# A change to a kernel

A Trainium2 kernel in raw Bass. Each change is traced through the code before it is run; then its result is given, and at the end why.

## The inputs

From the reference program:

~~~python
D_MODEL = 1024
BATCH = 1
SEQ = 1024
DEPTH = 2
GRID_W = 64
CTX_LEN = 256
HEAD_DIM = 64
A_HEADS = (3 * D_MODEL) // (8 * HEAD_DIM)
A_WIDTH = A_HEADS * HEAD_DIM
B_WIDTH = D_MODEL // 4
HYENA_ORDER = 2
C_HEADS = (3 * D_MODEL) // (8 * HEAD_DIM)
C_KV_HEADS = 2
C_WIDTH = C_HEADS * HEAD_DIM
C_KV_WIDTH = C_KV_HEADS * HEAD_DIM
MIX_WIDTH = A_WIDTH + B_WIDTH + C_WIDTH
SPLIT_SIZES = (A_WIDTH, A_WIDTH, A_WIDTH, A_WIDTH, (HYENA_ORDER + 1) * B_WIDTH, B_WIDTH, C_WIDTH, C_KV_WIDTH, C_KV_WIDTH, C_WIDTH)
IN_WIDTH = 4 * A_WIDTH + (HYENA_ORDER + 2) * B_WIDTH + 2 * C_WIDTH + 2 * C_KV_WIDTH
NA_KH = 8
NA_KW = 16
WINDOW = 128
C_BLOCK = 128
ROPE_BASE = 10000.0
HY_EMB = 33
HY_BANDS = (HY_EMB - 1) // 2
HY_FILTER_WIDTH = 64
HY_SHORT = 3
HY_FAST_DECAY = 0.3
HY_SLOW_DECAY = 1.5
HY_TARGET = 1e-2
RMS_EPS = 1e-6
NEG_INF = -1e30
kernel_name = 'hybrid_natten_hyena_swa_prefix_block'
_drawn_inputs = setup_inputs
def setup_inputs(seed: int = 0) -> dict:
    key = jax.random.key(seed)
    ks = jax.random.split(key, 22)
    f32 = jnp.float32
    def nrm(k, shape, s):
        return s * jax.random.normal(k, shape, f32)
    return {
        'x': nrm(ks[0], (BATCH, SEQ, D_MODEL), 1.0),
        'c': nrm(ks[1], (BATCH, D_MODEL), 1.0),
        'ctx': nrm(ks[2], (BATCH, CTX_LEN, D_MODEL), 1.0),
        'c_ctx': nrm(ks[3], (D_MODEL,), 1.0),
        'norm_g': 1.0 + nrm(ks[4], (DEPTH, D_MODEL), 0.02),
        'w_ada': nrm(ks[5], (DEPTH, D_MODEL, 3 * D_MODEL), 0.5 * D_MODEL ** -0.5),
        'b_ada': nrm(ks[6], (DEPTH, 3 * D_MODEL), 0.01),
        'w_in': nrm(ks[7], (DEPTH, D_MODEL, IN_WIDTH), D_MODEL ** -0.5),
        'w_out': nrm(ks[8], (DEPTH, MIX_WIDTH, D_MODEL), MIX_WIDTH ** -0.5),
        'na_rpb': nrm(ks[9], (DEPTH, A_HEADS, 2 * NA_KH - 1, 2 * NA_KW - 1), 0.1),
        'hy_conv_w': nrm(ks[10], (DEPTH, HY_SHORT, (HYENA_ORDER + 1) * B_WIDTH), HY_SHORT ** -0.5),
        'hy_conv_b': nrm(ks[11], (DEPTH, (HYENA_ORDER + 1) * B_WIDTH), 0.01),
        'hy_w1': nrm(ks[12], (DEPTH, HY_EMB, HY_FILTER_WIDTH), 1.0),
        'hy_b1': nrm(ks[13], (DEPTH, HY_FILTER_WIDTH), 0.1),
        'hy_freq1': 1.0 + nrm(ks[14], (DEPTH, HY_FILTER_WIDTH), 0.01),
        'hy_w2': nrm(ks[15], (DEPTH, HY_FILTER_WIDTH, HY_FILTER_WIDTH), HY_FILTER_WIDTH ** -0.5),
        'hy_b2': nrm(ks[16], (DEPTH, HY_FILTER_WIDTH), 0.1),
        'hy_freq2': 1.0 + nrm(ks[17], (DEPTH, HY_FILTER_WIDTH), 0.01),
        'hy_w3': nrm(ks[18], (DEPTH, HY_FILTER_WIDTH, 2 * HYENA_ORDER * B_WIDTH), HY_FILTER_WIDTH ** -0.5),
        'hy_d': nrm(ks[19], (DEPTH, HYENA_ORDER, B_WIDTH), 0.3),
        'sink': nrm(ks[20], (DEPTH, C_HEADS), 1.0),
        'final_g': 1.0 + nrm(ks[21], (D_MODEL,), 0.02),
    }
def setup_inputs(seed=0):
    import zlib
    import numpy as np
    out = dict(_drawn_inputs(seed))
    spreads = {}
    factors = {'ctx': 3.101,
     'norm_g': 4.897,
     'b_ada': 3.219,
     'na_rpb': 53.8,
     'hy_conv_b': 5.076,
     'hy_freq1': 2.859,
     'hy_freq2': 8.0,
     'sink': 8.0,
     'final_g': 7.619}
    for name, (base, spread) in spreads.items():
        noise = np.random.default_rng([zlib.crc32(name.encode()), seed]).standard_normal(out[name].shape)
        drawn = base * np.exp(spread * noise) if base else spread * noise
        out[name] = jnp.asarray(drawn.astype(out[name].dtype))
    for name, factor in factors.items():
        out[name] = (out[name] * factor).astype(out[name].dtype)
    return out
~~~

## The kernel

This version passes the check below. Parts that the changes do not touch are left out, as marked.

~~~python
import math
from contextlib import ExitStack
import numpy as np
import concourse.bass as bass
from concourse import mybir
F32 = mybir.dt.float32
ALU = mybir.AluOpType
ACT = mybir.ActivationFunctionType
P = 128
D = 1024
KC = D // P
SEQ, CTX = 1024, 256
TOK = SEQ + CTX
NT, NTC = SEQ // P, CTX // P
DEPTH = 2
GRID = 64
CH = 256
HD = 64
QSCALE = HD ** -0.5
EPS = 1e-6
NEG = -1e30
# ... lines 22 to 33 stand in the diff
NS_MAIN, NS_CTX = 9, 3
DFT_START = [0, 2, 4, 7, 10, 13, 16, 19, 22]
N_DFT = 25
SQ5, C1, S1 = math.sqrt(0.5), math.cos(math.pi / 8), math.sin(math.pi / 8)
TWO_PI_A, TWO_PI_B = 6.28125, 0.0019340515136718750
# ... lines 39 to 51 left out
def rope_tables():
    pos = np.arange(SEQ)
    row, col = pos // GRID, pos % GRID
# ... lines 55 to 62 left out
def attention_masks():
# ... lines 64 to 68 left out
    rows = np.zeros((P, 10, GRID), np.float32)
# ... lines 70 to 77 left out
def filter_tables(L):
# ... lines 79 to 88 left out
    late = dec[back]
    late[0] = 0.0
    both = np.concatenate([dec, late], 0).reshape(2 * L // P, P, CH)
    return feats, both.transpose(1, 0, 2).astype(np.float32)
def build(nc, A):
    ctx = ExitStack()
    with ctx:
        def sb(name, shape):
            return ctx.enter_context(nc.sbuf_tensor(name, shape, F32))
        act_t = sb("act_t", [P, KC, TOK])
        mix = sb("mix", [P, KC, TOK])
        ring = sb("ring", [P, RING, KC, P])
        R_SIZE = 26000
        region = sb("region", [P, R_SIZE])
        ident = sb("ident", [P, P])
        ones = sb("ones", [P, P])
        condT = sb("condT", [P, KC, 2])
        silu_c = sb("silu_c", [P, KC, 2])
        norm_g = sb("norm_g", [P, DEPTH + 1, KC])
        b_ada = sb("b_ada", [P, DEPTH, N_ADA])
        ada = sb("ada", [P, DEPTH, N_ADA, 2])
# ... lines 110 to 113 left out
        ps = ctx.enter_context(nc.psum_tensor("ps", [P, 8, 512], F32))
        def view(start, *shape):
            n = int(np.prod(shape))
            assert start + n <= R_SIZE, (start, shape)
            v = region[:, start:start + n]
            if len(shape) == 2:
                v = v.rearrange("p (a b) -> p a b", b=shape[1])
# ... lines 121 to 127 stand in the diff
        decay = view(4608, 2 * NT, CH)
        z_tm = view(9216, NT + NTC, CH)
        x1_tm = view(11776, NT + NTC, CH)
        dft_f = view(14336, N_DFT, P)
        dft_i = view(17536, N_DFT, P)
        PAD = TOK + 4
# ... lines 134 to 163 left out
        g_in = view(15616, 2, TOK)
        x_in = view(0, 2, TOK)
        fin = view(2560, 2, SEQ)
        def sem(name):
            return ctx.enter_context(nc.semaphore(name))
# ... lines 169 to 175 stand in the diff
        sq_ready = [sem(f"sq_ready{l}") for l in range(DEPTH + 1)]
        sq_used = [sem(f"sq_used{l}") for l in range(DEPTH + 1)]
        ms_ready, std_ready = sem("ms_ready"), sem("std_ready")
        ada_ready, scaled, h_ready = sem("ada_ready"), per_layer("scaled"), per_layer("h_ready")
        pads_set, dft_in, pc_ready, conv_ready = sem("pads_set"), per_layer("dft_in"), per_layer("pc_ready"), per_layer("conv_ready")
# ... lines 181 to 187 left out
        yt_ready, yt_mm, yt_taken, hyena_done = (per_layer(x) for x in ("yt_ready", "yt_mm", "yt_taken", "hyena_done"))
        v_mm, v_taken, rope_in, rope_done = (per_layer(x) for x in ("v_mm", "v_taken", "rope_in", "rope_done"))
        masks_in, traw_in, qst_zero = per_layer("masks_in"), per_layer("traw_in"), sem("qst_zero")
        qst_ready, s_ready, neg_ready, p_ready = sem("qst_ready"), sem("s_ready"), sem("neg_ready"), sem("p_ready")
        es_ready, pt_ready, pt_dve, pt_act = sem("es_ready"), sem("pt_ready"), sem("pt_dve"), sem("pt_act")
        o_ready, on_ready, ot_ready, ot_taken = sem("o_ready"), sem("on_ready"), sem("ot_ready"), sem("ot_taken")
        unit_step = sem("unit_step")
        g_mm, g_taken, mix_gated = (per_layer(x) for x in ("g_mm", "g_taken", "mix_gated"))
        g_stored = [[sem(f"g_stored{l}_{b}") for b in range(2)] for l in L2]
        g_in_in = [[sem(f"g_in_in{l}_{b}") for b in range(2)] for l in L2]
        xin_in = [[sem(f"xin_in{l}_{b}") for b in range(2)] for l in L2]
        x_stored, fin_ready = sem("x_stored"), sem("fin_ready")
        fin_out = [sem(f"fin_out{b}") for b in range(2)]
        vec_step = sem("vec_step")
# ... lines 202 to 204 left out
        class Steps:
            def __init__(self, eng):
                self.eng, self.open, self.at = eng, {}, {}
            def __call__(self, ins, sem=None):
                s = vec_step if sem is None else sem
                self.at[s.name] = self.at.get(s.name, 0) + 1
                ins.then_inc(s, 1)
                self.open[s.name] = (s, self.at[s.name])
            def join(self):
                for s, n in self.open.values():
                    self.eng.wait_ge(s, n)
# ... lines 216 to 221 stand in the diff
        def taken_before(l, stage):
            return l * TAKEN + dict(pb=0, q=N_PB, k=N_PB + N_Q, out=TAKEN - N_OUT, end=TAKEN)[stage]
        def gate_parts(l):
            return [(b, t, w) for b in range(N_G) for t, w in groups(ntok(l))]
        def done_at(l, stage):
            return STREAM_AT[l, stage]
# ... lines 228 to 250 left out
        before, counted = {}, [0, 0, 0]
# ... lines 252 to 258 left out
        def chunks(sec, ji):
            _, first, n = sec[4][ji]
            return [(i * P, NT + i) for i in range(NTC)] + [(CTX + i * P, first + i) for i in range(n)]
        block = ctx.enter_context(nc.Block())
        @block.sync
# ... lines 264 to 270 stand in the diff
                                 A["weights"][bass.ds(i * RING + s, 1)].rearrange("a p f -> (a p) f")
                                 ).then_inc(slot_in[s], 16)
# ... lines 273 to 284 stand in the diff
                for b in range(2):
                    g.memset(pc_in[:, b, 0:1], 0.0).then_inc(pads_set, 1)
                    g.memset(pc_in[:, b, SEQ + 1:SEQ + 3], 0.0).then_inc(pads_set, 1)
                    g.memset(pc_in[:, b, PAD - 1:PAD], 0.0).then_inc(pads_set, 1)
                pool.dma_start(dft_f, A["dft_f"]).then_inc(dft_in[l], 16)
                pool.dma_start(dft_i, A["dft_i"]).then_inc(dft_in[l], 16)
                pool.wait_ge(conv_ready[l], N_PB)
                pool.wait_ge(tp_ready[l], 4 * len(time_tiles(l)))
                pool.dma_start(w3f, A["w3"][l, 0]).then_inc(fl_in[l], 16)
                pool.dma_start(w3r, A["w3"][l, 1]).then_inc(fl_in[l], 16)
                pool.dma_start(w12, A["w12"][l]).then_inc(fl_in[l], 16)
                conv_n = x_n = 0
                for ji, (isctx, o, ns, nt) in enumerate(jobs(l)):
                    nm = "_ctx" if isctx else ""
                    if o == 0:
                        if isctx:
                            pool.wait_ge(yt_ready[l], 1)
                        pool.dma_start(feats[0:66, 0:nt * P], A["feats" + nm]).then_inc(fl_in[l], 16)
                    if ji:
                        pool.wait_ge(x_taken[l], x_n)
                    pool.dma_start(decay[:, 0:2 * nt], A["decay" + nm]).then_inc(dec_in[l], 16)
                    pool.dma_start(d_row[0:1], A["hy_d"][l, o:o + 1]).then_inc(drow_in[l], 16)
# ... lines 307 to 315 left out
                pool.wait_ge(hyena_done[l], 1)
                pool.dma_start(rope_cs, A["rope"]).then_inc(rope_in[l], 16)
# ... lines 318 to 335 left out
                pool.wait_ge(mix_gated[l], 1)
                for m in range(KC):
                    if m >= 2:
                        pool.wait_ge(block_taken, taken_before(l, "out") + m - 1)
                    pool.dma_start(x_in[:, m % 2], A["x_mid" if l else "x_blocks"][m]).then_inc(xin_in[l][m % 2], 16)
                    if l == 0 and m >= 1:
                        pool.wait_ge(block_taken, taken_before(l, "out") + m)
                        pool.dma_start(A["x_mid"][m - 1], act_t[:, m - 1]).then_inc(x_stored, 16)
                if l == 0:
                    pool.wait_ge(block_taken, taken_before(l, "end"))
                    pool.dma_start(A["x_mid"][KC - 1], act_t[:, KC - 1]).then_inc(x_stored, 16)
            for m in range(KC):
                pool.wait_ge(fin_ready, m + 1)
                pool.dma_start(A["out"][m], fin[:, m % 2]).then_inc(fin_out[m % 2], 16)
# ... lines 350 to 352 left out
        def _(pe):
            mm, tr = nc.tensor.matmul, nc.tensor.transpose
            at = [0]
            def over_blocks(n, emit):
                done = 0
                while done < n:
                    turns, base = (n - done) // RING, at[0] // RING
                    if at[0] % RING == 0 and turns >= 2:
                        with pe.Fori(0, turns) as i:
                            for s in range(RING):
                                pe.wait_ge(slot_in[s], (i + (base + 1)) * 16)
                                emit(i * RING + (done + s), s)
                        done += turns * RING
                        at[0] += turns * RING
                    else:
                        s = at[0] % RING
                        pe.wait_ge(slot_in[s], 16 * (base + 1))
# ... lines 370 to 391 stand in the diff
                    mm(out[:, 0:CH], mats[:, m0], spec[:, slot, 0], start=True, stop=True)
                    return mm(out[:, CH:], mats[:, m0 + 1], spec[:, slot, 0], start=True, stop=True)
                if slot < 2:
                    mm(out[:, 0:CH], mats[:, m0], spec[:, slot, 0], start=True, stop=False)
                    return mm(out[:, 0:CH], mats[:, m0 + 1], spec[:, slot, 1], start=False, stop=True)
                plus, minus = (m0 + 2, m0 + 1) if inverse else (m0 + 1, m0 + 2)
                mm(out, mats[:, m0], spec[:, slot].rearrange("p a c -> p (a c)"), start=True, stop=False,
                   skip_group_check=True)
                mm(out[:, 0:CH], mats[:, plus], spec[:, slot, 1], start=False, stop=False, skip_group_check=True)
                return mm(out[:, CH:], mats[:, minus], spec[:, slot, 0], start=False, stop=True, skip_group_check=True)
            def hyena(l, fill):
                net = taps = bf = xn = wn = 0
                for ji, (isctx, o, ns, nt) in enumerate(jobs(l)):
                    if o == 0:
                        pe.wait_ge(fl_in[l], 16 * (4 + isctx))
                        pe.wait_ge(block_taken, taken_before(l, "q"))
                        for gi, (t, w) in enumerate(groups(nt * P)):
                            last = mm(ps[:, gi, 0:w], w12[0:66, 0], feats[0:66, t:t + w], start=True, stop=True)
                        last.then_inc(mlp_mm[l], 1)
                        pe.wait_ge(hid_ready[l], net + 1)
                        for gi, (t, w) in enumerate(groups(nt * P)):
                            last = mm(ps[:, 2 + gi, 0:w], w12[:, 1], mlp[2][:, t:t + w], start=True, stop=True)
                        last.then_inc(mlp_mm[l], 1)
# ... lines 415 to 418 left out
                    for i in range(nt):
                        if taps >= 2:
                            pe.wait_ge(tap_ready[l], taps - 1)
                        for e in range(2):
                            t = 2 * i + e
                            last = mm(ps[:, 4 + taps % 2, e * CH:(e + 1) * CH], hid[:, (t % nt) * P:(t % nt + 1) * P],
# ... lines 425 to 454 left out
                    if o == 1:
                        pe.wait_ge(yt_ready[l], 1 + isctx)
                        for gi, (b, t0, w) in enumerate(back_tiles(isctx)):
                            if gi >= 2 or isctx:
                                pe.wait_ge(yt_taken[l], 4 * isctx + gi - 1 if gi >= 2 else 4)
                            for e in range(w):
                                last = tr(ps[:, 4 + gi % 2, e * P:(e + 1) * P], z_tm[:, t0 + e, b * P:(b + 1) * P], ident[:])
                            last.then_inc(yt_mm[l], 1)
            def attention(l, sec):
                name, _, kb, vcol, tiles = sec
                base, _, _ = before[l, name]
                nu = 2 * len(tiles)
                with pe.Fori(0, 3) as pr:
# ... lines 468 to 472 left out
                    def scores(k):
                        ji, par = divmod(k, 2)
                        _, first, n = tiles[ji]
# ... lines 476 to 479 left out
                        bank, q = 2 * (k % 2), q_st[:, ji % 2, par]
# ... lines 481 to 486 left out
                    def transpose_p(k):
# ... lines 488 to 493 left out
                        for c, (col, _) in enumerate(cs):
                            bank, at_col = (4, c) if c < half else (5, c - half)
                            last = tr(ps[:, bank, at_col * P:(at_col + 1) * P], p_sb[:, k % 2, col:col + P], ident[:])
                        last.then_inc(pt_ready, 1)
                    def times_v(k):
# ... lines 499 to 504 left out
                        for c, (_, t) in enumerate(cs):
                            v = v_tm[:, t, bass.ds(pr * P + par * HD, HD)] if kb is None else \
                                v_tm[:, t, vcol + par * HD:vcol + (par + 1) * HD]
                            last = mm(ps[:, 6 + ji % 2, par * HD:(par + 1) * HD], pt_sb[:, k % 2, c * P:(c + 1) * P], v,
                                      start=(c == 0), stop=(c == len(cs) - 1))
                        last.then_inc(o_ready, 1)
                    def half_of(_):
                        return pr * (nu // 2) + base // 2
                    def transpose_o(w):
                        pe.wait_ge(on_ready, u0 + (2 * w + 2))
                        tr(ps[:, 6 + w % 2, P:2 * P], o_sb[:, w % 2], ident[:]).then_inc(ot_ready, 1)
                    scores(0)
                    scores(1)
                    for k in range(nu):
                        transpose_p(k)
                        if k + 2 < nu:
                            scores(k + 2)
                        times_v(k)
# ... lines 523 to 533 stand in the diff
                    for _ in range(min(n, len(parts) - done[0])):
                        c = done[0]
                        b, t, w = parts[c]
                        s = at[0] % RING
                        if t == 0:
                            pe.wait_ge(slot_in[s], 16 * (at[0] // RING + 1))
                        if c >= 2:
                            pe.wait_ge(g_taken[l], c - 1)
                        for k in range(KC):
                            last = mm(ps[:, 6 + c % 2, 0:w], ring[:, s, k], act_t[:, k, t:t + w],
                                      start=(k == 0), stop=(k == KC - 1))
                        done[0] += 1
                        if t + w == ntok(l):
                            last.then_inc(block_done, 1)
                            at[0] += 1
# ... lines 549 to 564 stand in the diff
                    for gi, (t0, w) in enumerate(time_tiles(l)):
                        c = b * len(time_tiles(l)) + gi
                        if c >= 2:
                            pe.wait_ge(tp_taken[l], c - 1)
                        for t in range(t0, t0 + w):
                            col = 1 + t * P + (2 if t >= NT else 0)
                            last = tr(ps[:, 6 + c % 2, (t - t0) * P:(t - t0 + 1) * P], pc_out[:, b % 2, col:col + P], ident[:])
                        last.then_inc(tp_ready[l], 1)
                emit = project(act_t, n, taken_before(l, "pb"))
                def pb_block(idx, s):
                    emit(idx, s)
                    if 1 <= idx <= 4:
                        to_time(idx - 1)
                for b in range(N_PB):
                    s = at[0] % RING
                    pe.wait_ge(slot_in[s], 16 * (at[0] // RING + 1))
                    pb_block(b, s)
                    at[0] += 1
                pe.wait_ge(tp_taken[l], 4 * len(time_tiles(l)))
# ... lines 584 to 602 stand in the diff
                    for k in range(KC):
                        w = ring[:, slots[k // 2]].rearrange("p k m -> p (k m)")[:, (k % 2) * 512:(k % 2) * 512 + 512]
                        last = mm(ps[:, 6 + t % 2], act_t[:, k, t * P:(t + 1) * P], w, start=(k == 0), stop=(k == KC - 1))
                        if t == NT + NTC - 1 and k % 2:
                            last.then_inc(block_done, 1)
                    if t < NT + NTC - 1:
                        last.then_inc(v_mm[l], 1)
                at[0] += N_V
                pe.wait_ge(v_taken[l], NT + NTC)
                pe.wait_ge(rope_done[l], 1)
# ... lines 613 to 634 stand in the diff
                nu = 2 * len(tiles)
                with act.Fori(0, 3) as pr:
                    u0 = pr * nu + base
                    def exps(k):
                        n = CTX + tiles[k // 2][2] * P
# ... lines 640 to 647 left out
                    def take_pt(k):
# ... lines 649 to 653 left out
                        fn(pt_sb[:, k % 2, half * P:cs * P], ps[:, 5, 0:(cs - half) * P], ACT.Copy).then_inc(pt_act, 1)
# ... lines 655 to 659 left out
            def gate_filler(l):
                parts, done = gate_parts(l), [0]
                def fill(n):
                    for _ in range(min(n, len(parts) - done[0])):
                        c = done[0]
                        b, t, w = parts[c]
                        if t + w == ntok(l):
                            act.wait_ge(block_done, done_at(l, "g") + b + 1)
# ... lines 668 to 671 left out
                        elif l:
                            act.wait_ge(g_stored[0][c], 16 * (len(gate_parts(0)) // 2))
                        fn(g_st[:, c % 2, 0:w], ps[:, 6 + c % 2, 0:w], ACT.Silu).then_inc(g_taken[l], 1)
                        act.wait_ge(g_taken[l], c + 1)
                        if l and c == 0:
                            act.wait_ge(mix_gated[0], N_G)
# ... lines 678 to 692 stand in the diff
                        fn(act_t[:, k, t0:t1], act_t[:, k, t0:t1], ACT.Identity,
                           bias=ada[:, l, k, c:c + 1]).then_inc(h_ready[l], 1)
                act.wait_ge(pads_set, 6 * (l + 1))
                def pad_block(b):
                    act.wait_ge(block_done, done_at(l, "pb") + b + 1)
                    if b >= 2:
                        act.wait_ge(conv_ready[l], b - 1)
                    src = ps[:, 3 * (b % 2):3 * (b % 2) + 3].rearrange("p a b -> p (a b)")
                    fn(pc_in[:, b % 2, 1:1 + SEQ], src[:, 0:SEQ], ACT.Copy).then_inc(pc_ready[l], 1)
                    if l == 0:
                        fn(pc_in[:, b % 2, SEQ + 3:SEQ + 3 + CTX], src[:, SEQ:TOK], ACT.Copy).then_inc(pc_ready[l], 1)
                def take_tiles(b):
                    dst = z_tm if b < 2 else x1_tm
# ... lines 706 to 717 left out
                for ji, (isctx, o, ns, nt) in enumerate(jobs(l)):
                    at_taps, at_signal, at_slot, at_end = fills(l, isctx)
                    if o == 0:
                        for layer in range(2):
                            act.wait_ge(arg_ready[l], net + 1)
                            dst = mlp[2] if layer == 0 else hid
                            fn(dst[:, 0:nt * P], mlp[0][:, 0:nt * P], ACT.Sin).then_inc(hid_ready[l], 1)
                            net += 1
                    for i in range(nt):
# ... lines 727 to 729 left out
                        fn(sq_t(i), room[:, 2 * i:2 * i + 2].rearrange("p a b -> p (a b)"), ACT.Square).then_inc(tsq_ready[l], 1)
                    taps += nt
                    act.wait_ge(en_ready[l], ji + 1)
                    fn(k_rt, k_rt, ACT.Sqrt).then_inc(rt_ready[l], 1)
# ... lines 734 to 744 left out
                fill(len(gate_parts(l)))
                for t in range(NT + NTC):
                    if t < NT + NTC - 1:
                        act.wait_ge(v_mm[l], t + 1)
                    else:
                        act.wait_ge(block_done, done_at(l, "v") + N_V)
# ... lines 751 to 757 stand in the diff
            v = nc.vector
            step = Steps(dve)
            def tt(out, a, op, b, sem=None):
                step(v.tensor_tensor(out, a, b, op), sem)
            def stt(out, a, c, op, b, sem=None):
                step(v.scalar_tensor_tensor(out=out, in0=a, scalar=c, in1=b, op0=ALU.mult, op1=op), sem)
            def mul(out, a, c, sem=None):
                step(v.tensor_scalar(out, a, c, None, ALU.mult), sem)
# ... lines 766 to 775 stand in the diff
                a, k = mlp[0][:, 0:n], mlp[1][:, 0:n]
                step(v.tensor_scalar(a, src, b, f, add, mult))
                step.join()
                step(v.tensor_scalar(k, a, 1.0 / (2 * math.pi), ROUND, mult, add))
# ... lines 780 to 894 left out
            def hyena(l):
# ... lines 896 to 898 left out
                for ji, (isctx, o, ns, nt) in enumerate(jobs(l)):
# ... lines 900 to 981 left out
                    else:
                        step(v.memset(stat_h[:, 0:1], 0.0), yt_ready[l])
                        for gi, (b, t0, w) in enumerate(back_tiles(isctx)):
                            dve.wait_ge(yt_mm[l], back_n + 1)
                            dst = mix[:, b, t0 * P:(t0 + w) * P]
                            tt(dst, dst, mult, ps[:, 4 + gi % 2, 0:w * P], yt_taken[l])
                            back_n += 1
# ... lines 989 to 998 stand in the diff
                for blk in [mix[:, MIX_C + i, 0:SEQ] for i in range(3)] + [k_fm[:, N_K - 1, 0:SEQ]]:
                    step(v.stream_shuffle(rope_t[:, 0], blk, [i ^ 16 for i in range(32)]))
                    step.join()
                    tt(rope_t[:, 1], rope_t[:, 0], mult, rope_cs[:, 1])
                    tt(blk, blk, mult, rope_cs[:, 0])
# ... lines 1004 to 1008 left out
            def attention(l, sec):
                name, qb, kb, _, tiles = sec
                base, sinks, steps = before[l, name]
# ... lines 1012 to 1014 left out
                per = steps_of(name, nu)
                with dve.Fori(0, 3) as pr:
# ... lines 1017 to 1022 left out
                    def join():
                        dve.wait_ge(unit_step, pr * per + (steps + own[0]))
                    def q_block(j):
                        return mix[:, bass.ds(pr + qb, 1), j * P:(j + 1) * P].rearrange("p a b -> p (a b)")
                    def stage_q(w):
# ... lines 1028 to 1030 left out
                        for par in range(2):
                            src = mix[64 * par:64 * par + 64, bass.ds(pr + qb, 1), j * P:(j + 1) * P]
                            v.tensor_scalar(q_st[64 * par:64 * par + 64, w % 2, par], src.rearrange("p a b -> p (a b)"),
                                            QSCALE, None, mult).then_inc(qst_ready, 1)
                    def softmax_in(k):
                        j, first, n = tiles[k // 2]
# ... lines 1037 to 1042 left out
                        bank = 2 * (k % 2)
# ... lines 1044 to 1047 left out
                        if n:
# ... lines 1049 to 1053 left out
                            src = ps[:, bank:bank + 2].rearrange("p a b -> p (a b)")[:, 0:n * P]
# ... lines 1055 to 1067 left out
                    def divide(w):
# ... lines 1069 to 1080 left out
                        for par in range(2):
                            v.tensor_scalar(o_sb[:, w % 2, par * HD:(par + 1) * HD], ps[:, 6 + w % 2, par * HD:(par + 1) * HD],
                                            stat[:, 18 + par:19 + par], None, mult).then_inc(on_ready, 1)
                    def take_o(w):
                        dve.wait_ge(ot_ready, w0 + (w + 1))
                        v.tensor_scalar(q_block(tiles[w][0]), ps[:, 6 + w % 2, P:2 * P], 1.0, None, mult).then_inc(ot_taken, 1)
# ... lines 1087 to 1106 left out
                            take_o(k // 2 - 1)
                    divide(nw - 1)
                    take_o(nw - 1)
                    assert own[0] == per, (name, own[0], per)
            bf = None
# ... lines 1112 to 1119 stand in the diff
                if l:
                    dve.wait_ge(x_stored, 16 * KC)
                for k in range(KC):
                    for c, (t0, t1) in enumerate(((0, SEQ), (SEQ, TOK))):
                        stt(act_t[:, k, t0:t1], act_t[:, k, t0:t1], mod_a[:, k, c:c + 1], mult, rstd[:, t0:t1], scaled[l])
# ... lines 1125 to 1127 left out
                for b in range(N_PB):
# ... lines 1129 to 1137 left out
                    if b < 4:
                        stt(y[:, 1:1 + w], x[:, 2:2 + w], cw[2], add, y[:, 1:1 + w], conv_ready[l])
                    else:
                        if l == 0:
                            stt(mix[:, b - 4, SEQ:TOK], x[:, SEQ + 4:SEQ + 4 + CTX], cw[2], add, y[:, SEQ + 3:SEQ + 3 + CTX])
# ... lines 1143 to 1157 stand in the diff
                dve.wait_ge(traw_in[l], 16 * 12)
                dve.wait_ge(qst_zero, l + 1)
                for sec in sections(l):
                    attention(l, sec)
                for m in range(N_G):
# ... lines 1163 to 1165 left out
                for m in range(KC):
                    dve.wait_ge(block_done, done_at(l, "out") + m + 1)
                    dve.wait_ge(xin_in[l][m % 2], 16 * (m // 2 + 1))
                    src = ps[:, 3 * (m % 2):3 * (m % 2) + 3].rearrange("p a b -> p (a b)")
                    if l == 0:
                        stt(act_t[:, m, SEQ:TOK], src[:, SEQ:TOK], ada[:, l, 2 * KC + m, 1:2], add, x_in[:, m % 2, SEQ:TOK])
                    v.scalar_tensor_tensor(out=act_t[:, m, 0:SEQ], in0=src[:, 0:SEQ], scalar=ada[:, l, 2 * KC + m, 0:1],
                                           in1=x_in[:, m % 2, 0:SEQ], op0=mult, op1=add).then_inc(block_taken, 1)
# ... lines 1174 to 1179 left out
def lay_out(i):
    f = np.float32
    i = {k: np.asarray(v, f) for k, v in i.items()}
    o = {}
    blocks = lambda w, cols: [w[:, c].reshape(KC, P, P).transpose(1, 0, 2).reshape(P, KC * P) for c in cols]
    rng = lambda a, n: [np.arange(a + P * b, a + P * b + P) for b in range(n)]
    heads = lambda a: [np.concatenate([np.arange(a + HD * h, a + HD * h + HD) for h in C_HEAD_ORDER[p:p + 2]])
# ... lines 1187 to 1204 stand in the diff
    o["x_blocks"] = x.reshape(KC, P, TOK)
    o["cond"] = np.stack([col(i["c"][0], KC), col(i["c_ctx"], KC)], 2)
    o["norm_g"] = np.stack([col(i["norm_g"][l], KC) for l in range(DEPTH)] + [col(i["final_g"], KC)], 1)
    o["b_ada"] = np.stack([col(i["b_ada"][l], N_ADA) for l in range(DEPTH)], 1)
    o["conv_w"] = np.stack([np.stack([col(i["hy_conv_w"][l, t], 6) for t in range(3)] + [col(i["hy_conv_b"][l], 6)], 2)
                            for l in range(DEPTH)], 1)
# ... lines 1211 to 1246 left out
~~~

## The check

Each version is built for the chip and then run in the instruction-level simulator with its race detector on. The run must end, and the outputs must be finite and agree with the reference within bounds. A version can fail by a data race, a semaphore race, a deadlock, NaN or inf, wrong values, a read of memory that it has not written, or a refusal by the build. The simulator fills memory that was never written with NaN and refuses most reads of bytes that still belong to an earlier tile.

## Change 1, to the kernel above

~~~diff
--- before.py
+++ after.py
@@ -22,12 +22,22 @@
 LOWEST = -3.0e38
 N_ADA, N_PB, N_Q, N_K, N_V, N_G, N_OUT = 24, 6, 6, 4, 4, 8, 8
 RING = 4
-STREAM = [(0, "ada", N_ADA), (0, "pb", N_PB), (0, "g", N_G), (1, "ada", N_ADA), (0, "q", N_Q), (0, "k", N_K),
-          (0, "v", N_V), (0, "out", N_OUT), (1, "pb", N_PB), (1, "g", N_G), (1, "q", N_Q), (1, "k", N_K),
-          (1, "v", N_V), (1, "out", N_OUT)]
-N_STREAM = sum(n for _, _, n in STREAM)
-STREAM_AT = {(l, name): sum(n for _, _, n in STREAM[:i]) for i, (l, name, n) in enumerate(STREAM)}
-assert N_STREAM % RING == 0 and all(a % 2 == 0 for a in STREAM_AT.values())
+N_EARLY = 2 * KC
+LATE = [(0, "ada", b) for b in range(N_EARLY, N_ADA)] + [(1, "ada", b) for b in range(N_ADA)]
+LATE_PER = RING - 1
+N_LATE_FIRST = len(LATE) - LATE_PER * (N_Q + N_K)
+def stream():
+    stage = lambda l, name, n: [(l, name, b) for b in range(n)]
+    out = stage(0, "ada", N_EARLY) + stage(0, "pb", N_PB) + stage(0, "g", N_G) + LATE[:N_LATE_FIRST]
+    for i, block in enumerate(stage(0, "q", N_Q) + stage(0, "k", N_K)):
+        out += [block] + LATE[N_LATE_FIRST + LATE_PER * i:N_LATE_FIRST + LATE_PER * (i + 1)]
+    out += stage(0, "v", N_V) + stage(0, "out", N_OUT)
+    for name, n in (("pb", N_PB), ("g", N_G), ("q", N_Q), ("k", N_K), ("v", N_V), ("out", N_OUT)):
+        out += stage(1, name, n)
+    return out
+STREAM = stream()
+STREAM_AT = {(l, name): STREAM.index((l, name, 0)) for l, name, _ in STREAM if (l, name, 0) in STREAM}
+assert len(STREAM) % RING == 0 and all(a % 2 == 0 for (_, n), a in STREAM_AT.items() if n != "ada") and STREAM_AT[0, "q"] % RING == 0
 MIX_B, MIX_A, MIX_C = 0, 2, 5
 C_HEAD_ORDER = (0, 3, 1, 4, 2, 5)
 SLOT_R = (0, 8, 4, 2, 6, 1, 3, 7, 5)
@@ -121,7 +131,7 @@
             if len(shape) == 3:
                 v = v.rearrange("p (a b c) -> p a b c", b=shape[1], c=shape[2])
             return v
-        sq = view(0, 3, 512)
+        sq = view(12288, 3, 512)
         rstd = view(1536, TOK)
         spec = view(0, NS_MAIN, 2, CH)
         khat = view(4608, NS_MAIN, 2, CH)
@@ -169,7 +179,8 @@
         L2 = range(DEPTH)
         def per_layer(name):
             return [sem(f"{name}{l}") for l in L2]
-        consts_in, consts_set, x_loaded, silu_ready = sem("consts_in"), sem("consts_set"), sem("x_loaded"), sem("silu_ready")
+        consts_in, consts_set, cond_in, silu_ready = sem("consts_in"), sem("consts_set"), sem("cond_in"), sem("silu_ready")
+        x_loaded = [sem(f"x_loaded{k}") for k in range(KC)]
         slot_in = [sem(f"slot_in{s}") for s in range(RING)]
         block_done = sem("block_done")
         block_taken = sem("block_taken")
@@ -216,6 +227,8 @@
                 self.open = {}
         def ntok(l):
             return TOK if l == 0 else SEQ
+        def norm_parts(n):
+            return [(0, SEQ), (SEQ, TOK)][:1 if n == SEQ else 2]
         def groups(n):
             return [(t, min(512, n - t)) for t in range(0, n, 512)]
         TAKEN = N_PB + N_Q + N_K + N_OUT
@@ -264,7 +277,7 @@
         def _(sp):
             for s in range(RING):
                 sp.dma_start(ring[:, s].rearrange("p k m -> p (k m)"), A["weights"][s]).then_inc(slot_in[s], 16)
-            with sp.Fori(1, N_STREAM // RING) as i:
+            with sp.Fori(1, len(STREAM) // RING) as i:
                 for s in range(RING):
                     sp.wait_ge(block_done, i * RING + (s + 1 - RING))
                     sp.dma_start(ring[:, s].rearrange("p k m -> p (k m)"),
@@ -273,12 +286,13 @@
         @block.gpsimd
         def _(pool):
             g = nc.gpsimd
-            for dst, src in ((ident[:], A["ident"]), (condT[:], A["cond"]), (norm_g[:], A["norm_g"]),
+            g.memset(ones[:], 1.0).then_inc(consts_set, 1)
+            for k in range(KC):
+                pool.dma_start(act_t[:, k], A["x_blocks"][k]).then_inc(x_loaded[k], 16)
+            for dst, src in ((ident[:], A["ident"]), (norm_g[:], A["norm_g"]),
                              (b_ada[:], A["b_ada"]), (conv_w[:], A["conv_w"]), (f_small[:], A["f_small"]),
                              (sink[:], A["sink"])):
                 pool.dma_start(dst, src).then_inc(consts_in, 16)
-            pool.dma_start(act_t[:], A["x_blocks"].rearrange("m p t -> p m t")).then_inc(x_loaded, 16)
-            g.memset(ones[:], 1.0).then_inc(consts_set, 1)
             for l in L2:
                 if l:
                     pool.wait_ge(block_taken, taken_before(l, "pb"))
@@ -370,22 +384,25 @@
                         emit(done, s)
                         done += 1
                         at[0] += 1
-            def project(src, n, first_taken):
-                def emit(idx, s):
+            def project(src, n, first_taken, src_ready=None):
+                def emit(idx, s, parity=None):
+                    parity = s % 2 if parity is None else parity
                     if first_taken or not isinstance(idx, int) or idx >= 2:
                         pe.wait_ge(block_taken, idx + (first_taken - 1))
                     for k in range(KC):
+                        if src_ready is not None and isinstance(idx, int) and idx == 0:
+                            pe.wait_ge(src_ready, k + 1)
                         for gi, (t, w) in enumerate(groups(n)):
-                            last = mm(ps[:, 3 * (s % 2) + gi, 0:w], ring[:, s, k], src[:, k, t:t + w],
+                            last = mm(ps[:, 3 * parity + gi, 0:w], ring[:, s, k], src[:, k, t:t + w],
                                       start=(k == 0), stop=(k == KC - 1))
                     last.then_inc(block_done, 1)
                 return emit
-            def sum_of_squares(l, n):
+            def sum_of_squares(l, n, k):
                 for gi, (t, w) in enumerate(groups(n)):
-                    for k in range(KC):
-                        pe.wait_ge(sq_ready[l], gi * KC + k + 1)
-                        mm(ps[:, gi, 0:w], ones[:], sq[:, (gi * KC + k) % 3, 0:w],
-                           start=(k == 0), stop=(k == KC - 1)).then_inc(sq_used[l], 1)
+                    i = k * len(groups(n)) + gi
+                    pe.wait_ge(sq_ready[l], i + 1)
+                    mm(ps[:, 6 + gi, 0:w] if gi < 2 else ps[:, 2, CTX:CTX + w], ones[:], sq[:, i % 3, 0:w],
+                       start=(k == 0), stop=(k == KC - 1), skip_group_check=True).then_inc(sq_used[l], 1)
             def transform(mats, slot, bank, inverse):
                 m0, out = DFT_START[slot], ps[:, bank]
                 if slot < 2 and not inverse:
@@ -523,11 +540,25 @@
                         if k >= 2 and k % 2 == 0:
                             transpose_o(k // 2 - 1)
                     transpose_o(nu // 2 - 1)
-            def ada_block(idx, s):
-                out = ps[:, 7, bass.ds(idx * 2, 2)] if not isinstance(idx, int) else ps[:, 7, 2 * idx:2 * idx + 2]
-                for k in range(KC):
-                    last = mm(out, ring[:, s, k], silu_c[:, k], start=(k == 0), stop=(k == KC - 1))
-                last.then_inc(block_done, 1)
+            def ada_block(bank):
+                def emit(idx, s):
+                    out = ps[:, bank, 2 * idx:2 * idx + 2] if isinstance(idx, int) else ps[:, bank, bass.ds(idx * 2, 2)]
+                    for k in range(KC):
+                        last = mm(out, ring[:, s, k], silu_c[:, k], start=(k == 0), stop=(k == KC - 1))
+                    last.then_inc(block_done, 1)
+                return emit
+            def with_late(first, count, emit):
+                base = at[0] // RING
+                with pe.Fori(0, count // 2) as i:
+                    for e in range(2):
+                        for s in range(RING):
+                            pe.wait_ge(slot_in[s], (i * 2 + (base + e + 1)) * 16)
+                            if s == 0:
+                                emit(i * 2 + e, s, e)
+                            else:
+                                late(i * (2 * LATE_PER) + (N_LATE_FIRST + LATE_PER * (first + e) + s - 1), s)
+                at[0] += count * RING
+            late = ada_block(7)
             def gate_filler(l):
                 parts, done = gate_parts(l), [0]
                 def fill(n):
@@ -549,16 +580,16 @@
                         else:
                             last.then_inc(g_mm[l], 1)
                 return fill
-            pe.wait_ge(consts_in, 16 * 7)
+            pe.wait_ge(consts_in, 16 * 6)
             pe.wait_ge(consts_set, 1)
             pe.wait_ge(silu_ready, 1)
+            early = ada_block(5)
             for l in L2:
                 n = ntok(l)
-                if l:
-                    pe.wait_ge(block_taken, taken_before(l, "pb"))
-                else:
-                    over_blocks(N_ADA, ada_block)
-                sum_of_squares(l, TOK)
+                if l == 0:
+                    for k in range(KC):
+                        over_blocks(N_EARLY // KC, lambda idx, s, k=k: early(k * (N_EARLY // KC) + idx, s))
+                        sum_of_squares(l, TOK, k)
                 pe.wait_ge(h_ready[l], 2 * KC)
                 def to_time(b):
                     pe.wait_ge(conv_ready[l], b + 1)
@@ -584,19 +615,21 @@
                 fill = gate_filler(l)
                 hyena(l, fill)
                 fill(len(gate_parts(l)))
+                pe.wait_ge(g_taken[l], len(gate_parts(l)))
                 if l == 0:
-                    pe.wait_ge(g_taken[l], len(gate_parts(l)))
-                    over_blocks(N_ADA, ada_block)
-                    v_banks_free = ada_ready, DEPTH
+                    over_blocks(N_LATE_FIRST, late)
+                pe.wait_ge(hyena_done[l], 1)
+                q_emit, k_emit = project(act_t, n, taken_before(l, "q")), project(act_t, TOK, taken_before(l, "k"))
+                if l == 0:
+                    with_late(0, N_Q, q_emit)
+                    with_late(N_Q, N_K, k_emit)
                 else:
-                    v_banks_free = g_taken[l], len(gate_parts(l))
-                pe.wait_ge(hyena_done[l], 1)
-                over_blocks(N_Q, project(act_t, n, taken_before(l, "q")))
-                over_blocks(N_K, project(act_t, TOK, taken_before(l, "k")))
+                    over_blocks(N_Q, q_emit)
+                    over_blocks(N_K, k_emit)
                 slots = [(at[0] + i) % RING for i in range(N_V)]
                 for i, s in enumerate(slots):
                     pe.wait_ge(slot_in[s], 16 * ((at[0] + i) // RING + 1))
-                pe.wait_ge(*v_banks_free)
+                pe.wait_ge(ada_ready, 3)
                 for t in range(NT + NTC):
                     if t >= 2:
                         pe.wait_ge(v_taken[l], t - 1)
@@ -613,22 +646,30 @@
                 pe.wait_ge(qst_zero, l + 1)
                 for sec in sections(l):
                     attention(l, sec)
-                pe.wait_ge(mix_gated[l], N_G)
-                over_blocks(N_OUT, project(mix, n, taken_before(l, "out")))
-            pe.wait_ge(block_taken, DEPTH * TAKEN)
-            sum_of_squares(DEPTH, SEQ)
+                emit = project(mix, n, taken_before(l, "out"), mix_gated[l])
+                for m in range(N_OUT):
+                    over_blocks(1, lambda _, s, m=m: emit(m, s))
+                    if m:
+                        sum_of_squares(l + 1, n, m - 1)
+                sum_of_squares(l + 1, n, KC - 1)
         @block.scalar
         def _(act):
             fn = nc.scalar.activation
             def squares(l, n):
-                for gi, (t, w) in enumerate(groups(n)):
-                    for k in range(KC):
-                        i = gi * KC + k
+                ng = len(groups(n))
+                for k in range(KC):
+                    if l == 0:
+                        act.wait_ge(x_loaded[k], 16)
+                    else:
+                        act.wait_ge(block_taken, taken_before(l - 1, "out") + k + 1)
+                    for gi, (t, w) in enumerate(groups(n)):
+                        i = k * ng + gi
                         if i >= 3:
                             act.wait_ge(sq_used[l], i - 2)
                         fn(sq[:, i % 3, 0:w], act_t[:, k, t:t + w], ACT.Square).then_inc(sq_ready[l], 1)
-                act.wait_ge(ms_ready, l + 1)
-                fn(rstd[:, 0:n], rstd[:, 0:n], ACT.Sqrt).then_inc(std_ready, 1)
+                for c, (t0, t1) in enumerate(norm_parts(n)):
+                    act.wait_ge(ms_ready, 2 * l + c + 1)
+                    fn(rstd[:, t0:t1], rstd[:, t0:t1], ACT.Sqrt).then_inc(std_ready, 1)
             def attention(l, sec):
                 name, _, kb, _, tiles = sec
                 base, sinks, _ = before[l, name]
@@ -678,15 +719,14 @@
                         act.dma_start(A["gates"][b, :, t:t + w], g_st[:, c % 2, 0:w]).then_inc(g_stored[l][c % 2], 16)
                         done[0] += 1
                 return fill
-            act.wait_ge(consts_in, 16 * 7)
+            act.dma_start(condT[:], A["cond"]).then_inc(cond_in, 16)
+            act.wait_ge(cond_in, 16)
             fn(silu_c[:], condT[:], ACT.Silu).then_inc(silu_ready, 1)
-            act.wait_ge(x_loaded, 16)
+            act.wait_ge(consts_in, 16 * 6)
             for l in L2:
                 n = ntok(l)
-                if l:
-                    act.wait_ge(block_taken, taken_before(l, "pb"))
                 squares(l, TOK)
-                act.wait_ge(ada_ready, l + 1)
+                act.wait_ge(ada_ready, 3 if l else 1)
                 for k in range(KC):
                     for c, (t0, t1) in enumerate(((0, SEQ), (SEQ, TOK))):
                         act.wait_ge(scaled[l], 2 * k + c + 1)
@@ -751,7 +791,6 @@
                     fn(v_tm[:, t], ps[:, 6 + t % 2], ACT.Copy).then_inc(v_taken[l], 1)
                 for sec in sections(l):
                     attention(l, sec)
-            act.wait_ge(block_taken, DEPTH * TAKEN)
             squares(DEPTH, SEQ)
         @block.vector
         def _(dve):
@@ -766,10 +805,12 @@
             add, sub, mult = ALU.add, ALU.subtract, ALU.mult
             def norm(l, n):
                 dve.wait_ge(sq_used[l], KC * len(groups(n)))
-                src = ps[:, 0:3].rearrange("p a b -> p (a b)")
-                step(v.tensor_scalar(rstd[:, 0:n], src[:, 0:n], 1.0 / D, EPS, mult, add), ms_ready)
-                dve.wait_ge(std_ready, l + 1)
-                step(v.reciprocal(rstd[:, 0:n], rstd[:, 0:n]))
+                srcs = ps[:, 6:8].rearrange("p a b -> p (a b)"), ps[:, 2, CTX:2 * CTX]
+                for (t0, t1), src in zip(norm_parts(n), srcs):
+                    step(v.tensor_scalar(rstd[:, t0:t1], src, 1.0 / D, EPS, mult, add), ms_ready)
+                for c, (t0, t1) in enumerate(norm_parts(n)):
+                    dve.wait_ge(std_ready, 2 * l + c + 1)
+                    step(v.reciprocal(rstd[:, t0:t1], rstd[:, t0:t1]))
                 step.join()
             def reduce_arg(n, bank, b, f):
                 src = ps[:, bank:bank + 2].rearrange("p a b -> p (a b)")[:, 0:n]
@@ -989,10 +1030,11 @@
                 step.join()
                 step(v.memset(stat_h[:, 0:1], 0.0), hyena_done[l])
                 step.join()
-            def take_ada(l):
-                dve.wait_ge(block_done, done_at(l, "ada") + N_ADA)
-                tt(ada[:, l], ps[:, 7, 0:2 * N_ADA].rearrange("p (a b) -> p a b", b=2), add,
-                   b_ada[:, l].unsqueeze(2).broadcast_to([P, N_ADA, 2]), ada_ready)
+            def take_ada(l, first, bank, col, done):
+                dve.wait_ge(block_done, done)
+                n = min(N_ADA, first + (N_EARLY if bank == 5 else N_ADA)) - first
+                tt(ada[:, l, first:first + n], ps[:, bank, 2 * col:2 * (col + n)].rearrange("p (a b) -> p a b", b=2), add,
+                   b_ada[:, l, first:first + n].unsqueeze(2).broadcast_to([P, n, 2]), ada_ready)
                 step.join()
             def rope(l):
                 dve.wait_ge(rope_in[l], 16)
@@ -1112,8 +1154,8 @@
             for l in L2:
                 n = ntok(l)
                 if l == 0:
-                    dve.wait_ge(consts_in, 16 * 7)
-                    take_ada(0)
+                    dve.wait_ge(consts_in, 16 * 6)
+                    take_ada(0, 0, 5, 0, N_EARLY)
                 step(v.scalar_tensor_tensor(out=mod_a[:], in0=ada[:, l, KC:2 * KC], scalar=1.0,
                                             in1=norm_g[:, l].unsqueeze(2).broadcast_to([P, KC, 2]), op0=add, op1=mult))
                 norm(l, TOK)
@@ -1143,15 +1185,17 @@
                         stt(mix[:, b - 4, 0:SEQ], x[:, 2:2 + SEQ], cw[2], add, y[:, 1:1 + SEQ], conv_ready[l])
                     step.join()
                 hyena(l)
-                if l == 0:
-                    take_ada(1)
                 for dst, first, stage, count, width in ((mix, MIX_A, "q", N_Q, n), (k_fm, 0, "k", N_K, TOK)):
+                    apart = 1 if l else RING
                     with dve.Fori(0, count // 2) as i:
                         for e in range(2):
-                            dve.wait_ge(block_done, i * 2 + (done_at(l, stage) + e + 1))
+                            dve.wait_ge(block_done, i * (2 * apart) + (done_at(l, stage) + apart * e + 1))
                             src = ps[:, 3 * e:3 * e + 3].rearrange("p a b -> p (a b)")
                             v.tensor_scalar(dst[:, bass.ds(i * 2 + (first + e), 1), 0:width].rearrange("p a b -> p (a b)"),
                                             src[:, 0:width], 1.0, None, mult).then_inc(block_taken, 1)
+                if l == 0:
+                    take_ada(0, N_EARLY, 7, 0, STREAM_AT[0, "v"])
+                    take_ada(1, 0, 7, N_ADA - N_EARLY, STREAM_AT[0, "v"])
                 dve.wait_ge(block_taken, taken_before(l, "out"))
                 rope(l)
                 dve.wait_ge(masks_in[l], 16 * 3)
@@ -1187,18 +1231,16 @@
                        for p in (0, 2, 4)]
     per = []
     rows = np.concatenate(rng(384, 2) + rng(0, 3) + heads(640))
-    for l, name, _ in STREAM:
-        w = i["w_in"][l]
+    columns = {"ada": rng(0, N_ADA), "pb": rng(1536, 6), "q": rng(0, 3) + heads(2560), "k": rng(384, 3) + rng(2944, 1),
+               "g": rng(2304, 2) + rng(1152, 3) + heads(3200), "out": rng(0, 8)}
+    for l, name, b in STREAM:
         if name == "v":
+            w = i["w_in"][l]
             wv = np.concatenate([w[:, 768:1152], w[:, 3072:3200]], 1).reshape(KC, P, 512).transpose(1, 0, 2)
-            per += [wv[:, 2 * b:2 * b + 2].reshape(P, 1024) for b in range(N_V)]
-        elif name == "ada":
-            per += blocks(i["w_ada"][l], rng(0, N_ADA))
-        elif name == "out":
-            per += blocks(i["w_out"][l][rows], rng(0, 8))
+            per.append(wv[:, 2 * b:2 * b + 2].reshape(P, 1024))
         else:
-            per += blocks(w, {"pb": rng(1536, 6), "q": rng(0, 3) + heads(2560), "k": rng(384, 3) + rng(2944, 1),
-                              "g": rng(2304, 2) + rng(1152, 3) + heads(3200)}[name])
+            w = i["w_ada"][l] if name == "ada" else i["w_out"][l][rows] if name == "out" else i["w_in"][l]
+            per += blocks(w, [columns[name][b]])
     o["weights"] = np.stack(per)
     col = lambda a, n: a.reshape(n, P).T
     x = np.concatenate([i["x"][0], i["ctx"][0]], 0).T
~~~

### Trace

1. The hunks in order.
 - Stream: `STREAM` becomes one entry per block, with `LATE`, `N_EARLY` = 16 and `N_LATE_FIRST`.
 - `sq` moves to region columns 12288..13823.
 - Semaphores: `cond_in`, and one `x_loaded` per k. `norm_parts` is new.
 - SP loop bound: `len(STREAM) // RING`.
 - Pool: `ones` memset first, per-block x loads, six constants.
 - PE `project`: `parity` and `src_ready`. `sum_of_squares` goes k by k, into banks 6, 7 and bank 2 columns 256..511.
 - PE: `ada_block(bank)` with early in bank 5 and late in bank 7; `with_late`; the out loop interleaved with sums of squares.
 - ACT: `squares` k-major, waiting on `x_loaded[k]` or `block_taken`; the condition DMA moves here.
 - DVE: `norm` sources, `take_ada` in parts, `apart` in the q/k evacuation.
 - `lay_out`: one weight block per stream entry.

2. Stream arithmetic. `LATE` has 8 + 24 = 32 entries; `N_LATE_FIRST` = 32 - 30 = 2. Positions: ada 0..15, pb 16, g 22, late 30..31, q at 32, k at 56, v at 72, out at 76. Layer 1 has pb 84, g 90, q 98, k 104, v 108, out 112, end 120. 120 % 4 = 0, and `STREAM_AT[0, "q"]` = 32 is a multiple of 4. The asserts hold. `lay_out` appends one block per entry in the same order, so the weights match.

3. Do the ring waits match in `with_late`? For q, `at[0]` = 32 and base = 8. Trip i, e, s handles block 32 + 4(2i+e) + s, whose slot needs (9 + 2i + e)*16, which is the printed wait. The late index is 6i + 2 + 3(first+e) + s - 1. Its first value is 2 (s=1). In the k call (first=6, base=14) its last is 6 + 2 + 3*7 + 2 = 31, columns 62..63 of bank 7. DVE waits for `block_done` 33 + 4j for q block j, which is that block's own count. Closed.

4. `ada_ready` counts. `take_ada(0, 0, 5, 0, 16)` covers 16 columns and gives 1. The later calls cover 8 entries (16..23) and then 24 entries from column 16 of bank 7, giving 2 and 3. ACT waits 1 for layer 0, which reads ada entries 0..7; `mod_a` reads 8..15. Both lie in the early part. PE waits 3 before v overwrites banks 6 and 7, and DVE's calls wait for `block_done` 72, already issued by PE before that wait. No cycle.

5. Start-up. The constant list has six DMAs, matching `16 * 6`. `condT` is loaded and waited for by ACT before Silu. Each `act_t[:, k]` has its own semaphore, which ACT waits for before squaring; DVE scales only after `sq_used` reaches 24, hence after all loads. All of it is written before it is read.

6. Does the moved `sq` hit live data? In the out phase `x_in` is 0..2559, and `sq` is clear of it. `x1_tm` is 11776..14335, but it is refilled only after the norm. The attention views are left out; squares wait for an out block, and out follows attention. `rstd` (1536..2815) overlaps `x_in[:, 1]`, but `norm(1)` waits for `sq_used`, whose squares waited for all eight `block_taken`, so the reads are complete. Closed as far as the printed lines show.

7. Progress in the out loop. PE emits block 0, block 1, then `sum_of_squares(1, TOK, 0)`, which needs squares of block 0, which need `block_taken` for block 0. DVE can give that from block 0's `block_done`. Middle trip m=4: the sum for k=3 needs block 3 taken, already issued. The last sum, k=7, follows block 7. The index i = 3k + gi agrees on both engines; `sq_used` ends at 24. `ms_ready` totals 2 + 2 + 1 = 5, matching `2 * l + c + 1` for l = 2. No deadlock.

8. Are the sums' accumulation groups left alone in layer 0's first norm? Banks 6, 7 and 2 hold the three sums, and only bank 5 receives interleaved ada groups. The `start` of an ada group affects bank 5 alone. Correct there.

9. Are they left alone during layer 0's out projection, where the sum for layer 1 is built? Slot for out block m is (76 + m) % 4, so parity is m % 2. Even blocks write banks 0, 1 and `ps[:, 2, 0:256]` with `start=(k == 0)`. The context sum lives in `ps[:, 2, CTX:CTX + w]`, columns 256..511 of the same bank 2, with `start` only at k=0. The Trainium skill's page "PSUM — Partial Sum Buffer" states that a first matmul clears the written bits of the whole 2 KiB bank on the quadrants it writes, whichever columns it names, and that a later matmul without the flag then overwrites.

10. Trips by hand for bank 2, columns 256..511:
 - after blocks 0 and 1: sum k=0, start, holds s0;
 - block 2 starts in bank 2, bits cleared; sum k=1 overwrites: s1;
 - block 3 uses bank 5; sum k=2 adds: s1+s2;
 - block 4 clears; sum k=3 overwrites; block 5, sum k=4 adds: s3+s4;
 - block 6 clears; sum k=5 overwrites; block 7, sums k=6 and k=7 add: s5+s6+s7.
 `skip_group_check=True` quiets a group check and does not restore bits. The context mean square thus holds three of eight blocks, about 3/8 of its value, and `rstd` for the 256 context tokens is about 1.6 times too large. Nothing is NaN: the remaining sum is positive.

11. Does that value reach the output? `norm(1, TOK)` reads `ps[:, 2, CTX:2 * CTX]` into `rstd[:, SEQ:TOK]`, and `stt(act_t[:, k, t0:t1], ...)` applies it. Layer 1 projects k over `TOK` and v over all `NT + NTC` tiles, so context keys and values enter both attentions wrongly scaled. The output differs, finite.

12. Is bank 2 also shared across engines? After block 2, DVE reads bank 2 columns 0..255 (`src[:, SEQ:TOK]`), while PE may run the k=1 sum into columns 256..511; that sum waits only for block 1 taken. No wait orders the two, and the same page warns that different columns of one bank still collide. The bytes are disjoint. The DVE read of bank 2 comes first after `block_done`, while two 512-column matmuls precede the PE's bank-2 write, so actual overlap is possible rather than certain.

13. Layer 1's out projection has n = `SEQ`, so it touches banks 0, 1, 3, 4, and its sums sit alone in banks 6 and 7. The final norm is sound.

14. Weighing: the cleared bits of step 10 happen on every schedule, since PE order alone fixes them. The unordered bank-2 access of step 12 depends on timing and on bank-level detection; it is the main rival. The forecast is finite wrong values from the layer-1 context norm.

Verdict before the run: it gives wrong values (chance of passing: 4 in 100).

### Result

The version failed with a data race.

~~~text
PsumBankConflict: PSUM bank conflict (core 0): DVE READ(ps) and the earlier PE WRITE(ps) both use PSUM bank 2, partitions 0-31, and nothing orders them: the earlier instruction is PE instruction #2936 and engine DVE is only synchronized with PE instructions through #2933.
Prior Instruction I-3284 :  PE Matmult wait:S[sq_ready1]>=6 out=[dt.float32@ps_set+1280:[[4096, 128], [1, 256]]] in=[dt.float32@region_set+13312:[[26000, 128], [1, 256]], dt.float32@ones_set:[[128, 128], [1, 128]]] start_tensor_calc=False stop_tensor_calc=False tile_size=(128, 128) tile_position=(0, 0)  update:S[sq_used1]++1
Current Instruction I-9127 : DVE TensorScalarPtr wait:S[xin_in0_0]>=32 out=[dt.float32@act_t_set+3584:[[10240, 128], [1, 256]]] in=[dt.float32@ps_set+1024:[[4096, 128], [1, 256]], dt.float32@ada_set+37:[[96, 128], [1, 1]], dt.float32@region_set+1024:[[26000, 128], [1, 256]]] op0=AluOpType.mult reverse0=False op1=AluOpType.add reverse1=False apply_transpose=False is_tensor_scalar_addr=False is_scalar_tensor_tensor=True is_tensor_tensor_scan=False negate_second_output=False  update:S[vec_step]++1
~~~

## Trying a fix

Step 12 found this: PE #2936 is sum k=1 (`sq_ready1` 6, offset 1280); the DVE read at 1024 is out block m=2. A repair can keep bank 2's context sum after the last out block's evacuation; deferring it there also cures step 10's cleared bits, with no spare bank needed.

~~~diff
--- before.py
+++ after.py
@@ -228,4 +228,9 @@
         def ntok(l):
             return TOK if l == 0 else SEQ
+        def square_parts(n, k):
+            parts = [(2 * k + gi, k, gi, t, w) for gi, (t, w) in enumerate(groups(SEQ))]
+            if n == TOK and k == KC - 1:
+                parts += [(2 * KC + b, b, 2, SEQ, CTX) for b in range(KC)]
+            return parts
         def norm_parts(n):
             return [(0, SEQ), (SEQ, TOK)][:1 if n == SEQ else 2]
@@ -399,9 +404,8 @@
                 return emit
             def sum_of_squares(l, n, k):
-                for gi, (t, w) in enumerate(groups(n)):
-                    i = k * len(groups(n)) + gi
+                for i, b, gi, t, w in square_parts(n, k):
                     pe.wait_ge(sq_ready[l], i + 1)
                     mm(ps[:, 6 + gi, 0:w] if gi < 2 else ps[:, 2, CTX:CTX + w], ones[:], sq[:, i % 3, 0:w],
-                       start=(k == 0), stop=(k == KC - 1), skip_group_check=True).then_inc(sq_used[l], 1)
+                       start=(b == 0), stop=(b == KC - 1), skip_group_check=True).then_inc(sq_used[l], 1)
             def transform(mats, slot, bank, inverse):
                 m0, out = DFT_START[slot], ps[:, bank]
@@ -657,5 +661,4 @@
             fn = nc.scalar.activation
             def squares(l, n):
-                ng = len(groups(n))
                 for k in range(KC):
                     if l == 0:
@@ -663,9 +666,8 @@
                     else:
                         act.wait_ge(block_taken, taken_before(l - 1, "out") + k + 1)
-                    for gi, (t, w) in enumerate(groups(n)):
-                        i = k * ng + gi
+                    for i, b, _, t, w in square_parts(n, k):
                         if i >= 3:
                             act.wait_ge(sq_used[l], i - 2)
-                        fn(sq[:, i % 3, 0:w], act_t[:, k, t:t + w], ACT.Square).then_inc(sq_ready[l], 1)
+                        fn(sq[:, i % 3, 0:w], act_t[:, b, t:t + w], ACT.Square).then_inc(sq_ready[l], 1)
                 for c, (t0, t1) in enumerate(norm_parts(n)):
                     act.wait_ge(ms_ready, 2 * l + c + 1)
~~~

The first bank-2 sum now follows sixteen latent sums, the last of which needs every out block taken, so no DVE read or out-projection start meets it. ACT and PE share one index list: 24 squares for `TOK`, 16 for `SEQ`, matching `norm`. The new risk is index order; the older one is an overlap of `sq` with a left-out view, or another fault in layer 1, which the stopped run never reached. Both weigh less than the closed ordering. Chance of passing: 84 in 100.

The patched version passed the check.

The pass confirms that the reported conflict is gone; the cleared bits had no run of their own, and the patched version was not run on a chip. The patch cures both faults but gives up part of the k-by-k overlap, in layer 0's first norm too, where no out block uses bank 2. "after the last out block's evacuation" is too strict: block 6 is the last in bank 2. "sixteen latent sums" means sixteen sequence sums.

## Why change 1 failed

The deciding rule, in the message and on the PSUM page, goes by bank and quadrant, so disjoint columns need an order too. Before the change, `pe.wait_ge(block_taken, taken_before(l, "pb"))` held layer 1's sums until DVE had evacuated every out block of layer 0.

A run on a chip could go wrong. The PSUM page says overlapping accesses raise `PSUM_COLLISION` and the reader mostly gets wrong data. Whether the two overlap depends on timing (not run).

The trace in hindsight. Step 12 found the exact pair and said "No wait orders the two"; its "possible rather than certain" holds for an overlap in time. Step 14 went wrong in its weight: it said that the access "depends on timing", which assumes without checking that the detector needs such an overlap, made it only the rival, and so forecast finite wrong values where the run reports a data race. The check's "race detector on", its "data race" among the ways to fail, the same-bank rule that step 12 itself cites and the missing wait for block 2 were enough to make it the first forecast. Step 12's "comes first after `block_done`" holds only among DVE's own two reads of the block, not against the PE write: `dve.wait_ge(xin_in[l][m % 2], 16 * (m // 2 + 1))` stands before that read, and the message names the PE write as the earlier of the two. The message confirms that lack of order is reported.

The first meeting point is also earlier: the conflict arises in layer 0's out projection, while the wrong context norm of steps 9 to 11 shows only in later outputs.

To carry over. When a change places an accumulator in unused columns of a PSUM bank that other work still uses, check at every trip that waits, direct or through other engines, order any two engines' accesses to that bank and quadrant, and that no other group's start there clears the accumulator's written bits between its matmuls. A missing order is enough for the race detector, whatever the timing.
